# A change to a kernel

A Trainium2 kernel in Tile. Each change is traced through the code before it is run; then its result is given, and at the end why.

## The inputs

From the reference program:

~~~python
D_MODEL = 1024
BATCH = 1
SEQ = 256
DEPTH = 2
CTX_LEN = 256
GRID_W = 64
N_MIXERS = 2
N_HEADS = 8
HEAD_DIM = 64
V_DIM = 2 * HEAD_DIM
QK_WIDTH = N_HEADS * 2 * HEAD_DIM
V_WIDTH = N_HEADS * V_DIM
ROPE_THETA = 10000.0
ROPE_PAIRS = HEAD_DIM // 4
N_FOURIER_GROUPS = 4
FOURIER_GROUP = D_MODEL // N_FOURIER_GROUPS
D_FF = 2816
N_MOD = 9
Q_BLOCK = 128
EPS = 1e-6
N_ATTN_LAYERS = (DEPTH + N_MIXERS - 1) // N_MIXERS
N_FOURIER_LAYERS = DEPTH // N_MIXERS
DEPTH_2 = 1
CHUNK = 64
SB_BLOCK = 128
SB_HEADS = 8
SB_HEAD_DIM = 64
SB_WIDTH = SB_HEADS * SB_HEAD_DIM
RET_HEADS = 8
RET_QK_DIM = 64
RET_V_DIM = 128
RET_QK_WIDTH = RET_HEADS * RET_QK_DIM
RET_V_WIDTH = RET_HEADS * RET_V_DIM
IN_COLS = 3 * SB_WIDTH + 2 * RET_QK_WIDTH + 2 * RET_V_WIDTH
N_BRANCHES = 2
ROPE_BASE = 10000.0
N_GROUPS = 4
EXPERTS_PER_GROUP = 4
N_EXPERTS = N_GROUPS * EXPERTS_PER_GROUP
TOP_K_IN_GROUP = 2
D_FF_EXPERT = 512
_drawn_inputs = setup_inputs
def setup_inputs(seed=0):
    out = dict(first_inputs(seed))
    for name, value in second_inputs(seed + 1).items():
        if name != "x":
            out[name + "_2"] = value
    return out
def setup_inputs(seed=0):
    import zlib
    import numpy as np
    out = dict(_drawn_inputs(seed))
    spreads = {}
    factors = {'attn_q_g': 3.68,
     'attn_k_g': 4.026,
     'attn_lam_q1': 3.816,
     'attn_lam_k1': 5.071,
     'attn_lam_q2': 3.929,
     'attn_lam_k2': 8.0,
     'norm_mix_g_2': 2.679,
     'b_gate_2': 6.304,
     'ret_norm_g_2': 5.062,
     'norm_ffn_g_2': 3.184,
     'b_group_router_2': 4.149,
     'b_expert_router_2': 4.061,
     'norm_final_g_2': 2.841}
    for name, (base, spread) in spreads.items():
        noise = np.random.default_rng([zlib.crc32(name.encode()), seed]).standard_normal(out[name].shape)
        drawn = base * np.exp(spread * noise) if base else spread * noise
        out[name] = __import__('jax').numpy.asarray(drawn.astype(out[name].dtype))
    for name, factor in factors.items():
        out[name] = (out[name] * factor).astype(out[name].dtype)
    return out
~~~

## The kernel

This version passes the check below. Parts that the changes do not touch are left out, as marked.

~~~python
import math
from contextlib import ExitStack
import concourse.bass as bass
from concourse import mybir
from concourse.bass import MemoryType
F32 = mybir.dt.float32
F32R = mybir.dt.float32r
I32 = mybir.dt.int32
AF = mybir.ActivationFunctionType
ALU = mybir.AluOpType
AX = mybir.AxisListType
P = 128
D = 1024
KD = D // P
T = 256
DFF = 2816
KF = DFF // P
NH = 8
EPS = 1e-6
# ... lines 20 to 22 left out
NSLOT = NE * CAP
LAMBDA_INIT = 0.8 - 0.6 * math.exp(-0.3 * 0)
class Body:
    def __init__(self, tc, A, out, stop=None, dbg=None):
        self.tc, self.nc, self.A, self.out = tc, tc.nc, A, out
        self.stop, self.dbg = stop, dbg
    def split(self, hi, lo, src):
        nc = self.nc
        nc.scalar.copy(hi, src)
        nc.vector.tensor_tensor(lo, src, hi.bitcast(F32), op=ALU.subtract)
    def raw_unit(self, src, shape):
        n = 1
        for s in shape[1:]:
            n *= s
        t = self.wp.tile([P, 2048], F32, name="raw", tag="raw", bufs=self.raw_bufs)
        v = t[:, :n]
        if len(shape) == 3:
            v = v.rearrange("p (k c) -> p k c", c=shape[2])
        elif len(shape) == 4:
            v = v.rearrange("p (k a c) -> p k a c", a=shape[2], c=shape[3])
        if len(shape) == 4:
            for a in range(shape[2]):
                self.nc.sync.dma_start(v[:, :, a], src[:, :, a])
        else:
            self.nc.sync.dma_start(v, src)
        return t[:, :n]
    def split_unit(self, src, shape):
        raw = self.raw_unit(src, shape)
        n = raw.shape[1]
        hi = self.wp.tile([P, 2048], F32R, name="whi", tag="whi", bufs=self.split_bufs)[:, :n]
        lo = self.wp.tile([P, 2048], F32R, name="wlo", tag="wlo", bufs=self.split_bufs)[:, :n]
        self.split(hi, lo, raw)
        c = n // shape[1]
        return [x.rearrange("p (k c) -> p k c", c=c) for x in (hi, lo)]
    def three(self, out, wh, wl, xh, xl, start, stop, weights_move=False):
        mm = self.nc.tensor.matmul
        for n, (w, x) in enumerate(((wh, xh), (wh, xl), (wl, xh))):
# ... lines 60 to 66 stand in the diff
        self.nc.tensor.transpose(out, in_, self.ident)
# ... lines 68 to 112 stand in the diff
        whos = [0, 1] if ys else [0]
        acc = {w: wp.tile([P, 512], F32, name=f"macc{w}", bufs=1) for w in whos}
        for u in range(2):
            raw = self.raw_unit(self.wmod[layer][:, u * 4:u * 4 + 4, j * 512:(j + 1) * 512], (P, 4, 512))
            raw = raw.rearrange("p (k c) -> p k c", c=512)
            for k in range(4):
                kk = 4 * u + k
                for w in whos:
                    s = self.silc[:, kk, w:w + 1]
                    if kk == 0:
                        nc.vector.tensor_scalar(acc[w], raw[:, k], s, None, op0=ALU.mult)
                    else:
                        nc.vector.scalar_tensor_tensor(acc[w], raw[:, k], s, acc[w], op0=ALU.mult, op1=ALU.add)
        ps = self.smtile("mod")
        for w in whos:
            for f in range(4):
                nc.tensor.matmul(ps[:, 4 * w + f:4 * w + f + 1], acc[w][:, f * P:(f + 1) * P], self.ones_col,
                                 start=w == 0 and f == 0, stop=w == whos[-1] and f == 3, skip_group_check=True)
        o = grp * 8 + half * 4
        for w in whos:
            nc.vector.tensor_tensor(self.modc[layer, w][:, o:o + 4], ps[:, 4 * w:4 * w + 4],
                                    self.bmod[layer][:, o:o + 4], op=ALU.add)
    def mod_chunk_pe(self, layer, j):
        nc, wp = self.nc, self.wp
        grp, half = divmod(j, 2)
        ps = self.mmtile("modp")
        for u in range(2):
            raw = self.raw_unit(self.wmod[layer][:, u * 4:u * 4 + 4, j * 512:(j + 1) * 512], (P, 4, 512))
            raw = raw.rearrange("p (k c) -> p k c", c=512)
            for k in range(4):
                nc.tensor.matmul(ps[32 * k:32 * k + 32, :], self.silc32[:, 4 * u + k, :], raw[:, k],
                                 start=u == 0, stop=u == 1, tile_position=(0, 32 * k), skip_group_check=True)
        part = wp.tile([P, 512], F32, name="mpart", tag="macc0", bufs=1)
        nc.scalar.copy(part, ps)
        p2 = self.smtile("mod")
        for f in range(4):
            nc.tensor.matmul(p2[:, 2 * f:2 * f + 2], part[:, f * P:(f + 1) * P], self.modsel,
                             start=f == 0, stop=f == 3, skip_group_check=True)
        o = grp * 8 + half * 4
        v = p2[:, 0:8].rearrange("p (f w) -> p w f", w=2)
        for w in range(2):
            nc.vector.tensor_tensor(self.modc[layer, w][:, o:o + 4], v[:, w], self.bmod[layer][:, o:o + 4],
                                    op=ALU.add)
    def mod_scale(self, layer, w, n):
        t = self.acols[layer, w, n]
        g = (3 * n + 1) * 8
        self.nc.vector.scalar_tensor_tensor(t, self.modc[layer, w][:, g:g + 8], 1.0,
                                            self.ng[:, (layer * 3 + n) * 8:(layer * 3 + n) * 8 + 8],
                                            op0=ALU.add, op1=ALU.mult)
    def mod_half(self, layer, w, n):
        g = (3 * n + 2) * 8
        v = self.modc[layer, w][:, g:g + 8]
# ... lines 165 to 182 stand in the diff
        for part in parts:
            hid = []
            for blk in range(part // 2):
                c0 = (f0 + 2 * blk) * P
                if N == T:
                    pair = [self.mmtile("gu") for _ in range(2)]
                    acc = lambda a, j: pair[j][:, a * T:(a + 1) * T]
                else:
                    pair = [[self.mmtile("gu") for _ in range(2)] for _ in range(2)]
# ... lines 192 to 204 stand in the diff
                    hf = wk.tile([P, N], F32, name="hf", bufs=2)
                    nc.vector.tensor_tensor(hf, acc(1, j), sg, op=ALU.mult)
                    h = wk.tile([P, 2, N], F32R, name="hid", bufs=parts[0] + 1)
                    self.split(h[:, 0], h[:, 1], hf)
                    hid.append(h)
                self.fill()
            for half in range(2):
                if N == T:
                    banks = [self.mmtile("dn") for _ in range(2)]
                    acc = lambda d: banks[d // 2][:, (d % 2) * T:(d % 2 + 1) * T]
                else:
                    banks = [self.mmtile("dn") for _ in range(4)]
                    acc = lambda d: banks[d][:, :]
                k0 = 0
                while k0 < part:
                    nk = min(4, part - k0)
                    wh, wl = self.split_unit(dn[:, f0 + k0:f0 + k0 + nk, half * 512:half * 512 + 512], (P, nk, 512))
                    order = [(d, k) for d in range(4) for k in range(nk)]
                    for d, k in order:
                        s = slice(d * P, (d + 1) * P)
                        h = hid[k0 + k]
                        self.three(acc(d), wh[:, k, s], wl[:, k, s], h[:, 0], h[:, 1],
                                   start=k0 + k == 0 and (d % 2 == 0 or N != T), stop=k0 + k == part - 1)
                    k0 += nk
                for d in range(4):
                    dd = half * 4 + d
                    for w, r in enumerate(res):
                        nc.vector.scalar_tensor_tensor(r[:, dd], acc(d)[:, w * T:(w + 1) * T],
                                                       self.mcol(layer, w, 3 * n + 2, dd), r[:, dd],
# ... lines 234 to 251 stand in the diff
            acc = lambda d: banks[d // 2][:, (d % 2) * T:(d % 2 + 1) * T]
        else:
            banks = [self.mmtile("fm") for _ in range(4)]
            acc = lambda d: banks[d][:, :]
        for u in range(nk // 4):
            wh, wl = self.split_unit(wv[:, 4 * u:4 * u + 4], (P, 4, 512))
            for d2 in range(2):
                for k in range(4):
                    for d in (2 * d2, 2 * d2 + 1):
                        kk = 4 * u + k
                        s = slice(d * P, (d + 1) * P)
                        self.three(acc(d), wh[:, k, s], wl[:, k, s], rhs(kk, 0), rhs(kk, 1),
                                   start=kk == 0 and (d % 2 == 0 or N != T), stop=kk == nk - 1)
        for d in range(4):
            done(d, acc(d))
    def chunk_tm(self, wv, lhs, nt, done):
        banks = [self.mmtile("tm") for _ in range(nt)]
        for u in range(2):
            wh, wl = self.split_unit(wv[:, 4 * u:4 * u + 4], (P, 4, 512))
            for t in range(nt):
                for k in range(4):
                    kk = 4 * u + k
                    self.three(banks[t], wh[:, k], wl[:, k], lhs(kk, 0, t), lhs(kk, 1, t),
                               start=kk == 0, stop=kk == KD - 1, weights_move=True)
        for t in range(nt):
            done(t, banks[t])
    def run(self):
        tc, nc, A = self.tc, self.nc, self.A
        with ExitStack() as ctx:
# ... lines 281 to 290 stand in the diff
                    return self.dump()
                self.block2()
                if self.stop:
                    return self.dump()
            if self.stop == "b2":
                return
            self.moe()
    def dump(self):
        self.nc.sync.dma_start(self.dbg.rearrange("(k p) t -> p k t", p=P), self.xT)
# ... lines 300 to 314 stand in the diff
        nc.vector.memset(self.mhalf, -0.5)
        ps = self.smtile("crow")
# ... lines 317 to 350 stand in the diff
            t = cp.tile([P, 72], F32, name=f"bmod{l}")
            p_ = self.smtile("bm")
            nc.tensor.transpose(p_[:, 0:72], bm[l], self.ident[:72, :72])
            nc.vector.tensor_copy(t, p_[:, 0:72])
            self.bmod.append(t)
        self.vc = cp.tile([P, nv], F32, name="vcols")
        p_ = self.smtile("vr")
        nc.tensor.transpose(p_[:, 0:nv], vr[:nv], self.ident[:nv, :nv])
        nc.vector.tensor_copy(self.vc, p_[:, 0:nv])
        self.ng = self.vc[:, 0:48]
        self.modc, self.acols = {}, {}
# ... lines 362 to 367 stand in the diff
    def vcol(self, name, k=0):
        o = self.voff[name] + k
        return self.vc[:, o:o + 1]
    def lam_rows(self):
# ... lines 372 to 378 stand in the diff
            nc.vector.scalar_tensor_tensor(j, r[:, 2 * n, :], 1.0, r[:, 2 * n + 1, :], op0=ALU.mult, op1=ALU.mult,
                                           accum_out=s[:, n:n + 1])
        self.lams = s
    def lam_col(self):
        nc, cp = self.nc, self.cp
        e = cp.tile([1, 2], F32, name="lame")
        nc.scalar.activation(e, self.lams, AF.Exp)
        n = cp.tile([1, 1], F32, name="lamn")
        nc.vector.tensor_tensor(n, e[:, 1:2], e[:, 0:1], op=ALU.subtract)
        nc.vector.tensor_scalar(n, n, -LAMBDA_INIT, None, op0=ALU.add)
        one = cp.tile([1, P], F32, name="lamo")
        nc.vector.memset(one, 1.0)
        ps = self.smtile("lam")
        nc.tensor.matmul(ps[:, 0:1], one, n, start=True, stop=True)
        t = cp.tile([P, 1], F32, name="nlam")
        nc.vector.tensor_copy(t, ps[:, 0:1])
        return t
    def layers(self):
        tc, nc, A = self.tc, self.nc, self.A
        with ExitStack() as c0:
# ... lines 399 to 408 stand in the diff
                            p_ = self.mmtile("xt")
                            for k in range(4):
                                o = t * D + (4 * q + k) * P
# ... lines 412 to 466 stand in the diff
        tc, nc, A = self.tc, self.nc, self.A
        wk = c0.enter_context(tc.tile_pool(name="att", bufs=1))
        def const(name, shape):
            t = wk.tile(list(shape), F32, name=name)
            nc.sync.dma_start(t, A[name])
            return t
        sin = const("asin", (P, T))
# ... lines 474 to 477 left out
        b64 = const("b64", (P, 2))
        tabs = {}
        for n in ("qg", "kg"):
# ... lines 481 to 485 left out
        subg = wk.tile([P, 1], F32, name="subg8")
        nc.vector.tensor_scalar(subg, self.vcol("subg"), 1.0 - LAMBDA_INIT, None, op0=ALU.mult)
# ... lines 488 to 490 left out
        h = wk.tile([P, 2, KD, 2 * T], F32R, name="hbig", tag="hbig")
        for w, r in enumerate((self.xT, self.yT)):
            self.norm(lambda k: r[:, k], lambda k: self.acols[0, w, 1][:, k:k + 1],
# ... lines 494 to 498 left out
        def rope(raw, n, dst_t):
# ... lines 500 to 502 left out
            t1 = wk.tile([P, T], F32, name="ro1", tag="w256", bufs=7)
            nc.vector.tensor_tensor(t1, raw, ct, op=ALU.mult)
            t2 = wk.tile([P, T], F32, name="ro2", tag="w256", bufs=7)
            nc.vector.tensor_tensor(t2, rot[:, :T], sin, op=ALU.mult)
            nc.vector.tensor_tensor(dst_t, t1, t2, op=ALU.add)
        def rstds(sq, nt):
            s = self.smtile("ss")
# ... lines 510 to 512 left out
            ms = wk.tile([P, 8], F32, name="ms8", bufs=2)
# ... lines 514 to 517 left out
        def k_done(c):
            def f(d, ap):
                hd = 4 * c + d
                raw = wk.tile([P, 2 * T], F32, name="kraw", tag="w512", bufs=5)
                nc.scalar.copy(raw, ap)
                sq = wk.tile([P, 2 * T], F32, name="ksq", tag="w512", bufs=5)
                nc.vector.tensor_tensor(sq, raw, raw, op=ALU.mult)
                r = rstds(sq, 4)
                rx = wk.tile([P, 8, 64], F32, name="rx", tag="w512", bufs=5)
                nc.vector.tensor_copy(rx, r.unsqueeze(2).to_broadcast([P, 8, 64]))
                rb = self.smtile("rb")
                for t in range(4):
                    lh = rx[:, 2 * t:2 * t + 2].rearrange("p a b -> p (a b)")
                    nc.tensor.matmul(rb[:, t * P:(t + 1) * P], lh, self.ident, start=t == 0, stop=t == 3,
                                     skip_group_check=True)
                t3 = wk.tile([P, T], F32, name="ro3", tag="w256", bufs=7)
                rope(raw[:, :T], "kg", t3)
                nc.vector.tensor_tensor(kT[:, hd, :T], t3, rb[:, :T], op=ALU.mult)
                nc.vector.scalar_tensor_tensor(kT[:, hd, T:], raw[:, T:], self.vcol("kg"), rb[:, T:],
                                               op0=ALU.mult, op1=ALU.mult)
            return f
        def q_done(c):
            def f(d, ap):
                hd = 4 * c + d
                raw = wk.tile([P, 2 * T], F32, name="kraw", tag="w512", bufs=5)
                nc.scalar.copy(raw[:, :T], ap)
                sq = wk.tile([P, 2 * T], F32, name="ksq", tag="w512", bufs=5)
                nc.vector.tensor_tensor(sq[:, :T], raw[:, :T], raw[:, :T], op=ALU.mult)
                r = rstds(sq, 2)
                nc.vector.tensor_scalar(rq8[:, hd], r[:, 0:4], 0.125, None, op0=ALU.mult)
                rope(raw[:, :T], "qg", qT[:, hd])
            return f
        for c in range(2):
            self.chunk_fm(wq[:, :, D + 512 * c:D + 512 * c + 512], lambda k, hl: h[:, hl, k, :], 2 * T, k_done(c))
            self.chunk_fm(wq[:, :, 512 * c:512 * c + 512], lambda k, hl: h[:, hl, k, :T], T, q_done(c))
        def scores(hd, aT):
# ... lines 554 to 560 stand in the diff
                    nc.vector.reduce_max(mx, ps, axis=AX.X)
                    sc = rq8[:, hd, 2 * t + c:2 * t + c + 1]
                    nb = wk.tile([P, 1], F32, name="nb", bufs=3)
                    nc.vector.tensor_scalar(nb, mx, sc, -1.0, op0=ALU.mult, op1=ALU.mult)
                    e = wk.tile([P, 2 * T], F32, name="pex", tag="w512", bufs=5)
                    nc.scalar.activation(e, ps, AF.Exp, scale=sc, bias=nb, accum_out=sm[:, c:c + 1])
                    ex.append(e)
                r = wk.tile([P, 2], F32, name="rsm", bufs=2)
                nc.vector.reciprocal(r, sm)
                nc.vector.tensor_tensor(r[:, 1:2], r[:, 1:2], nlam, op=ALU.mult)
                a = wk.tile([P, 2 * T], F32, name="amat", tag="w512", bufs=5)
                nc.vector.tensor_scalar(a, ex[0], r[:, 0:1], None, op0=ALU.mult)
                nc.vector.scalar_tensor_tensor(a, ex[1], r[:, 1:2], a, op0=ALU.mult, op1=ALU.add)
                tp = self.smtile("atp")
                for kt in range(4):
                    self.transpose(tp[:, kt * P:(kt + 1) * P], a[:, kt * P:(kt + 1) * P])
# ... lines 577 to 587 stand in the diff
                          lambda t, ap, c=c: nc.scalar.copy(v[:, t, c * 512:(c + 1) * 512], ap))
# ... lines 589 to 599 stand in the diff
            nc.scalar.activation(sq, po[:, :T], AF.Square)
            s = self.smtile("ss")
            for t in range(2):
                nc.tensor.matmul(s[:, t:t + 1], sq[:, t * P:(t + 1) * P], od, start=t == 0, stop=t == 1,
                                 skip_group_check=True)
            ms = wk.tile([P, 8], F32, name="ms8", bufs=2)
            nc.vector.tensor_scalar(ms[:, :2], s[:, :2], EPS, None, op0=ALU.add)
            r = wk.tile([P, 8], F32, name="rs8", bufs=2)
            self.pow_rsqrt(r[:, :2], ms[:, :2])
            rb = self.bcast_cols(r, 2)
            of = wk.tile([P, T], F32, name="of", tag="w256", bufs=7)
            nc.vector.tensor_tensor(of, ob, rb[:, :T], op=ALU.mult)
            self.split(oT[:, 0, hd, :T], oT[:, 1, hd, :T], of)
        self.project(A["attn_w_o"][0], lambda k, hl: oT[:, hl, k, :T], lambda d: self.mcol(0, 0, 5, d))
    def fourier(self):
        tc, nc, A = self.tc, self.nc, self.A
        with tc.tile_pool(name="fou", bufs=1) as wk:
# ... lines 617 to 619 left out
            self.split(dft[0], dft[1], raw)
            h = wk.tile([P, 2, KD, T], F32R, name="hT")
            self.norm(lambda k: self.xT[:, k], lambda k: self.acols[1, 0, 1][:, k:k + 1],
                      lambda k: self.mcol(1, 0, 3, k), lambda k, hl: h[:, hl, k], wk)
            X = wk.tile([P, 2, 2, 4, 512], F32R, name="X")
            for g in range(4):
                for t in range(2):
                    ps = self.mmtile("f1")
# ... lines 628 to 633 left out
            for g in range(4):
                for e in range(2):
                    ps = self.mmtile("f2")
# ... lines 637 to 646 left out
    def block2(self):
        tc, nc, A = self.tc, self.nc, self.A
        with tc.tile_pool(name="b2", bufs=1) as wk:
            def const(name, shape):
                t = wk.tile(list(shape), F32, name=name)
                nc.sync.dma_start(t, A[name])
                return t
# ... lines 654 to 662 left out
            h = wk.tile([P, 2, KD, T], F32R, name="hT", tag="h16", bufs=1)
# ... lines 664 to 677 left out
            def qk(ps, q, k, hd):
                s = slice(64 * (hd % 2), 64 * (hd % 2) + 64)
                b = hd // 2
                mm = nc.tensor.matmul
# ... lines 682 to 684 left out
            def stick(hd):
# ... lines 686 to 700 left out
                mm = nc.tensor.matmul
# ... lines 702 to 711 left out
            def stick_pair(b):
                po = self.mmtile("sbo")
                for i in range(2):
                    hd = 2 * b + i
# ... lines 716 to 718 left out
                    mm = nc.tensor.matmul
# ... lines 720 to 727 left out
                def f(d, ap):
                    n = 4 * c + d
                    nc.scalar.activation(gt[:, n], ap, AF.Exp, scale=-1.0, bias=nbg[:, n:n + 1])
                    nc.gpsimd.tensor_scalar(gt[:, n], gt[:, n], 1.0, None, op0=ALU.add)
                    nc.vector.reciprocal(gt[:, n], gt[:, n])
# ... lines 733 to 743 left out
            def rot_done(dst, scale):
                def f(d, ap):
                    raw = wk.tile([P, T], F32, name="rraw", tag="w256", bufs=8)
                    nc.scalar.activation(raw, ap, AF.Copy, scale=scale)
                    rp = self.smtile("rrot")
                    nc.tensor.matmul(rp[:, :T], rperm, raw, start=True, stop=True)
                    t1 = wk.tile([P, T], F32, name="rt1", tag="w256", bufs=8)
                    nc.gpsimd.tensor_tensor(t1, raw, rcos, op=ALU.mult)
                    t2 = wk.tile([P, T], F32, name="rt2", tag="w256", bufs=8)
                    nc.vector.tensor_tensor(t2, rp[:, :T], rsin, op=ALU.mult)
                    nc.vector.tensor_tensor(dst[:, d], t1, t2, op=ALU.add)
# ... lines 755 to 764 left out
                    nc.gpsimd.tensor_scalar(rg[:, n], rg[:, n], self.vcol("ret", n), None, op0=ALU.mult)
# ... lines 766 to 769 left out
            for hd in range(NH):
                s_ = self.mmtile("rs")
# ... lines 772 to 776 left out
                po = self.mmtile("ro")
# ... lines 778 to 786 left out
                ss = self.smtile("ss")
# ... lines 788 to 809 left out
        tc, nc, A = self.tc, self.nc, self.A
        mm = nc.tensor.matmul
# ... lines 812 to 814 left out
            def const(name, shape):
                t = wk.tile(list(shape), F32, name=name)
                nc.sync.dma_start(t, A[name])
                return t
# ... lines 819 to 918 left out
            S = wk.tile([P, 2, NSLOT], F32R, name="S")
# ... lines 920 to 1087 left out
    A = {k: nc.dram_tensor(f"in_{k}_dram", s, F32, kind="ExternalInput").ap() for k, s in shapes.items()}
# ... lines 1089 to 1102 left out
~~~

## The check

Each version is built for the chip and then run in the instruction-level simulator with its race detector on. The run must end, and the outputs must be finite and agree with the reference within bounds. A version can fail by a data race, a semaphore race, a deadlock, NaN or inf, wrong values, a read of memory that it has not written, or a refusal by the build. The simulator fills memory that was never written with NaN and refuses most reads of bytes that still belong to an earlier tile. Tile gives a tile its slot at its first write; tiles of one tag take their slots in the order in which the code first writes them, while other ready work may be reordered; a deadlock over slots is found when the kernel is built.

## Change 1, to the kernel above

~~~diff
--- before.py
+++ after.py
@@ -60,7 +60,9 @@
             a, b = (x, w) if weights_move else (w, x)
             mm(out, a, b, start=start and n == 0, stop=stop and n == 2, skip_group_check=True)
     def mmtile(self, name="mm"):
-        return self.ps.tile([P, 512], F32, name=name, tag="mm", bufs=6)
+        return self.ps.tile([P, 512], F32, name=name, tag="mm", bufs=4)
+    def attile(self, name="at"):
+        return self.ps.tile([P, 512], F32, name=name, tag="at", bufs=2)
     def smtile(self, name="sm"):
         return self.ps.tile([P, 512], F32, name=name, tag="sm", bufs=2)
     def transpose(self, out, in_):
@@ -68,45 +70,52 @@
     def pow_rsqrt(self, out, ms):
         n = ms.shape[1]
         self.nc.gpsimd.tensor_tensor(out, ms, self.mhalf[:, :n], op=ALU.pow)
-    def rstd_bcast(self, squares, ntok, wk):
-        nc = self.nc
-        nt = ntok // P
-        ss = self.smtile("ss")
-        for k in range(KD):
-            sq = squares(k)
-            for t in range(nt):
-                nc.tensor.matmul(ss[:, t:t + 1], sq[:, t * P:(t + 1) * P], self.ones_col,
-                                 start=k == 0 and t == 0, stop=k == KD - 1 and t == nt - 1,
-                                 skip_group_check=True)
-        ms = wk.tile([P, 4], F32, name="ms", bufs=2)
-        nc.vector.tensor_scalar(ms[:, :nt], ss[:, :nt], 1.0 / D, EPS, op0=ALU.mult, op1=ALU.add)
-        r = wk.tile([P, 4], F32, name="rs", bufs=2)
-        self.pow_rsqrt(r[:, :nt], ms[:, :nt])
-        return self.bcast_cols(r, nt)
     def bcast_cols(self, r, nt):
         rb = self.smtile("rb")
         for t in range(nt):
             self.nc.tensor.matmul(rb[:, t * P:(t + 1) * P], r[:, t:t + 1].to_broadcast([P, P]),
                                   self.ident, start=t == 0, stop=t == nt - 1, skip_group_check=True)
         return rb
-    def norm(self, src, acol, bcol, dst, wk, keep=None, tag=None, nb=3):
+    def rstd(self, src, wk, tag=None, nb=3):
         nc = self.nc
-        def squares(k):
+        nt = T // P
+        sqs, acc = [], None
+        for k in range(KD):
             s = wk.tile([P, T], F32, name="sq", tag=tag or "sq", bufs=nb)
             nc.scalar.activation(s, src(k), AF.Square)
-            return s
-        rb = self.rstd_bcast(squares, T, wk)
+            if k == 0:
+                acc = s
+            elif k < KD - 2:
+                nc.gpsimd.tensor_tensor(acc, acc, s, op=ALU.add)
+            else:
+                sqs.append(s)
+        ss = self.smtile("ss")
+        sqs = [acc] + sqs
+        for n, s in enumerate(sqs):
+            for t in range(nt):
+                nc.tensor.matmul(ss[:, t:t + 1], s[:, t * P:(t + 1) * P], self.ones_col,
+                                 start=n == 0 and t == 0, stop=n == len(sqs) - 1 and t == nt - 1,
+                                 skip_group_check=True)
+        ms = wk.tile([P, 2], F32, name="ms", bufs=2)
+        nc.vector.tensor_scalar(ms, ss[:, :nt], 1.0 / D, EPS, op0=ALU.mult, op1=ALU.add)
+        r = wk.tile([P, 2], F32, name="rs", bufs=2)
+        self.pow_rsqrt(r, ms)
+        return self.bcast_cols(r, nt)
+    def norm(self, src, acol, bcol, dst, wk, keep=None, tag=None, nb=3, rb=None):
+        nc = self.nc
+        if rb is None:
+            rb = self.rstd(src, wk, tag, nb)
         for k in range(KD):
+            t = keep(k) if keep else wk.tile([P, T], F32, name="nt", tag=tag or "nt", bufs=nb)
+            nc.vector.scalar_tensor_tensor(t, src(k), acol(k), rb[:, :T], op0=ALU.mult, op1=ALU.mult)
+            if dst is None:
+                continue
             if bcol is None:
-                t2 = keep(k) if keep else wk.tile([P, T], F32, name="nt2", tag=tag or "nt2", bufs=nb)
-                nc.vector.scalar_tensor_tensor(t2, src(k), acol(k), rb[:, :T], op0=ALU.mult, op1=ALU.mult)
+                self.split(dst(k, 0), dst(k, 1), t)
             else:
-                t1 = wk.tile([P, T], F32, name="nt1", tag=tag or "nt1", bufs=nb)
-                nc.vector.tensor_tensor(t1, src(k), rb[:, :T], op=ALU.mult)
-                t2 = wk.tile([P, T], F32, name="nt2", tag=tag or "nt2", bufs=nb)
-                nc.gpsimd.tensor_scalar(t2, t1, acol(k), bcol(k), op0=ALU.mult, op1=ALU.add)
-            if dst is not None:
-                self.split(dst(k, 0), dst(k, 1), t2)
+                nc.scalar.activation(dst(k, 0), t, AF.Identity, bias=bcol(k))
+                nc.vector.scalar_tensor_tensor(dst(k, 1), t, bcol(k), dst(k, 0).bitcast(F32),
+                                               op0=ALU.add, op1=ALU.subtract)
     def mod_chunk(self, layer, j, ys):
         nc, wp = self.nc, self.wp
         grp, half = divmod(j, 2)
@@ -165,18 +174,18 @@
         self.nc.vector.tensor_scalar(v, v, 0.5, None, op0=ALU.mult)
     def mcol(self, layer, w, grp, k):
         return self.modc[layer, w][:, grp * 8 + k:grp * 8 + k + 1]
-    def fill(self, n=1):
-        for _ in range(n):
-            if self.fillers:
-                self.fillers.pop(0)()
-    def ffn(self, layer, n, w_gu, w_d, ys, wk, parts, hT):
+    def fill(self):
+        if self.fillers:
+            for f in self.fillers.pop(0):
+                f()
+    def ffn(self, layer, n, w_gu, w_d, ys, wk, parts, hT, rbs=(None, None)):
         nc = self.nc
         N = 2 * T if ys else T
         res = [self.xT, self.yT] if ys else [self.xT]
         for w, r in enumerate(res):
             self.norm(lambda k: r[:, k], lambda k: self.acols[layer, w, n][:, k:k + 1],
                       lambda k: self.mcol(layer, w, 3 * n, k),
-                      lambda k, hl: hT[:, hl, k, w * T:(w + 1) * T], wk)
+                      lambda k, hl: hT[:, hl, k, w * T:(w + 1) * T], wk, rb=rbs[w])
         gu = w_gu.rearrange("(k p) (a f) -> p k a f", p=P, a=2)
         dn = w_d.rearrange("(f p) c -> p f c", p=P)
         f0 = 0
@@ -192,13 +201,15 @@
                     acc = lambda a, j: pair[j][a][:, :]
                 for u in range(2):
                     wh, wl = self.split_unit(gu[:, 4 * u:4 * u + 4, :, c0:c0 + 256], (P, 4, 2, 256))
-                    for j in range(2):
-                        for k in range(4):
-                            kk = 4 * u + k
-                            for a in range(2):
-                                s = slice(a * 256 + j * P, a * 256 + (j + 1) * P)
-                                self.three(acc(a, j), wh[:, k, s], wl[:, k, s], hT[:, 0, kk, :N], hT[:, 1, kk, :N],
-                                           start=kk == 0 and (a == 0 or N != T), stop=kk == KD - 1)
+                    order = [(j, k) for j in range(2) for k in range(4)]
+                    if u == 0:
+                        order = [(j, k) for k in range(4) for j in range(2)]
+                    for j, k in order:
+                        kk = 4 * u + k
+                        for a in range(2):
+                            s = slice(a * 256 + j * P, a * 256 + (j + 1) * P)
+                            self.three(acc(a, j), wh[:, k, s], wl[:, k, s], hT[:, 0, kk, :N], hT[:, 1, kk, :N],
+                                       start=kk == 0 and (a == 0 or N != T), stop=kk == KD - 1)
                 for j in range(2):
                     sg = wk.tile([P, N], F32, name="sg", bufs=2)
                     nc.scalar.activation(sg, acc(0, j), AF.Silu)
@@ -234,18 +245,31 @@
                                                        op0=ALU.mult, op1=ALU.add)
                 self.fill()
             f0 += part
-    def project(self, w, rhs, gate, nk=KD):
+    def project(self, w, rhs, gate):
         nc = self.nc
         wv = w.rearrange("(k p) c -> p k c", p=P)
-        for half in range(2):
-            def done(d, ap, half=half):
-                dd = half * 4 + d
-                if gate is None:
-                    nc.vector.tensor_tensor(self.xT[:, dd], ap, self.xT[:, dd], op=ALU.add)
-                else:
-                    nc.vector.scalar_tensor_tensor(self.xT[:, dd], ap, gate(dd), self.xT[:, dd],
-                                                   op0=ALU.mult, op1=ALU.add)
-            self.chunk_fm(wv[:, :, half * 512:(half + 1) * 512], rhs, T, done, nk)
+        banks = [self.mmtile("pr") for _ in range(4)]
+        for u in range(2):
+            for half in range(2):
+                wh, wl = self.split_unit(wv[:, 4 * u:4 * u + 4, half * 512:(half + 1) * 512], (P, 4, 512))
+                for d2 in range(2):
+                    for k in range(4):
+                        for d in (2 * d2, 2 * d2 + 1):
+                            kk = 4 * u + k
+                            s = slice(d * P, (d + 1) * P)
+                            b = banks[2 * half + d2][:, (d % 2) * T:(d % 2 + 1) * T]
+                            self.three(b, wh[:, k, s], wl[:, k, s], rhs(kk, 0), rhs(kk, 1),
+                                       start=kk == 0 and d % 2 == 0, stop=kk == KD - 1)
+                    if u == 0:
+                        continue
+                    for d in (2 * d2, 2 * d2 + 1):
+                        dd = half * 4 + d
+                        b = banks[2 * half + d2][:, (d % 2) * T:(d % 2 + 1) * T]
+                        if gate is None:
+                            nc.vector.tensor_tensor(self.xT[:, dd], b, self.xT[:, dd], op=ALU.add)
+                        else:
+                            nc.vector.scalar_tensor_tensor(self.xT[:, dd], b, gate(dd), self.xT[:, dd],
+                                                           op0=ALU.mult, op1=ALU.add)
     def chunk_fm(self, wv, rhs, N, done, nk=KD):
         if N == T:
             banks = [self.mmtile("fm") for _ in range(2)]
@@ -281,10 +305,8 @@
             self.ctx = ctx
             self.cp = ctx.enter_context(tc.tile_pool(name="const", bufs=1))
             self.ps = ctx.enter_context(tc.tile_pool(name="psum", bufs=1, space=MemoryType.PSUM))
-            with tc.tile_pool(name="rows", bufs=1) as self.rp:
-                self.setup()
             with ExitStack() as c2:
-                self.raw_bufs, self.split_bufs = 5, 3
+                self.raw_bufs, self.split_bufs = 4, 3
                 self.wp = c2.enter_context(tc.tile_pool(name="w", bufs=1))
                 self.layers()
                 if self.stop:
@@ -300,15 +322,41 @@
     def setup(self):
         nc, A, cp = self.nc, self.A, self.cp
         dma = nc.sync.dma_start
-        def const(name, shape):
-            t = cp.tile(list(shape), F32, name=name)
-            dma(t, A[name])
-            return t
-        self.ident = const("ident", (P, P))
-        rows = self.rp.tile([16, P], F32, name="crows")
+        dma2 = nc.gpsimd.dma_start
+        rp = self.rp
+        rows = rp.tile([16, P], F32, name="crows")
         dma(rows[0:8], A["c"].rearrange("o (k p) -> (o k) p", p=P))
         dma(rows[8:16], A["c_ctx"].rearrange("(k p) -> k p", p=P))
-        self.modsel = const("modsel", (P, 2))
+        self.ident = cp.tile([P, P], F32, name="ident")
+        dma(self.ident, A["ident"])
+        bm = []
+        vr = rp.tile([107, P], F32, name="vrows")
+        self.voff = {}
+        o = 0
+        for name, n, ap in (
+            ("ng", 48, A["norm_g"].rearrange("l n (k p) -> (l n k) p", p=P)),
+            ("nmix", 8, A["norm_mix_g_2"].rearrange("l (k p) -> (l k) p", p=P)),
+            ("nffn", 8, A["norm_ffn_g_2"].rearrange("l (k p) -> (l k) p", p=P)),
+            ("ret", 8, A["ret_norm_g_2"].rearrange("l (k p) -> (l k) p", p=P)),
+            ("bgate", 16, A["b_gate_2"].rearrange("l (k p) -> (l k) p", p=P)),
+            ("subg", 1, A["attn_sub_g"]),
+        ):
+            dma2(vr[o:o + n], ap)
+            self.voff[name] = o
+            o += n
+            if name == "ng":
+                self.modsel = cp.tile([P, 2], F32, name="modsel")
+                dma2(self.modsel, A["modsel"])
+                for l in range(2):
+                    r = rp.tile([72, P], F32, name=f"bmrows{l}")
+                    dma2(r, A["b_mod"][l].rearrange("(r p) -> r p", p=P))
+                    bm.append(r)
+        for name, src in (("qg", "attn_q_g"), ("kg", "attn_k_g")):
+            dma2(vr[o:o + 1, 0:64], A[src])
+            dma2(vr[o:o + 1, 64:128], A[src])
+            self.voff[name] = o
+            o += 1
+        nv = o
         self.ones_col = cp.tile([P, 1], F32, name="ones_col")
         nc.vector.memset(self.ones_col, 1.0)
         self.mhalf = cp.tile([P, 64], F32, name="mhalf")
@@ -317,34 +365,9 @@
         nc.tensor.transpose(ps[:, 0:16], rows, self.ident[:16, :16])
         self.silc = cp.tile([P, 8, 2], F32, name="silc")
         nc.scalar.activation(self.silc, ps[:, 0:16].rearrange("p (w k) -> p k w", w=2), AF.Silu)
-        self.silc32 = cp.tile([P, 8, 32], F32, name="silc32")
+        self.silc32 = rp.tile([P, 8, 32], F32, name="silc32")
         nc.vector.memset(self.silc32, 0.0)
         nc.vector.tensor_copy(self.silc32[:, :, 0:2], self.silc)
-        bm = []
-        for l in range(2):
-            r = self.rp.tile([72, P], F32, name=f"bmrows{l}")
-            dma(r, A["b_mod"][l].rearrange("(r p) -> r p", p=P))
-            bm.append(r)
-        vr = self.rp.tile([107, P], F32, name="vrows")
-        o = 0
-        self.voff = {}
-        for name, n, ap in (
-            ("ng", 48, A["norm_g"].rearrange("l n (k p) -> (l n k) p", p=P)),
-            ("nmix", 8, A["norm_mix_g_2"].rearrange("l (k p) -> (l k) p", p=P)),
-            ("nffn", 8, A["norm_ffn_g_2"].rearrange("l (k p) -> (l k) p", p=P)),
-            ("ret", 8, A["ret_norm_g_2"].rearrange("l (k p) -> (l k) p", p=P)),
-            ("bgate", 16, A["b_gate_2"].rearrange("l (k p) -> (l k) p", p=P)),
-            ("subg", 1, A["attn_sub_g"]),
-        ):
-            dma(vr[o:o + n], ap)
-            self.voff[name] = o
-            o += n
-        for name, src in (("qg", "attn_q_g"), ("kg", "attn_k_g")):
-            dma(vr[o:o + 1, 0:64], A[src])
-            dma(vr[o:o + 1, 64:128], A[src])
-            self.voff[name] = o
-            o += 1
-        nv = o
         self.xT = cp.tile([P, KD, T], F32, name="xT")
         self.bmod = []
         for l in range(2):
@@ -362,6 +385,8 @@
         for l, w in ((0, 0), (0, 1), (1, 0)):
             self.modc[l, w] = cp.tile([P, 72], F32, name=f"modc{l}{w}")
             for n in range(3):
+                if (w, n) == (1, 2):
+                    continue
                 self.acols[l, w, n] = cp.tile([P, 8], F32, name=f"acol{l}{w}{n}")
         self.wmod = [A["w_mod"][l].rearrange("(k p) c -> p k c", p=P) for l in range(2)]
         self.lam_rows()
@@ -372,7 +397,7 @@
         nc, A, cp = self.nc, self.A, self.cp
         r = self.rp.tile([1, 4, 64], F32, name="lamr")
         for n, name in enumerate(("attn_lam_q1", "attn_lam_k1", "attn_lam_q2", "attn_lam_k2")):
-            nc.sync.dma_start(r[:, n, :], A[name])
+            nc.gpsimd.dma_start(r[:, n, :], A[name])
         s = cp.tile([1, 2], F32, name="lams")
         j = self.rp.tile([1, 64], F32, name="lamj")
         for n in range(2):
@@ -399,10 +424,10 @@
             yp = c0.enter_context(tc.tile_pool(name="y", bufs=1))
             self.yp = yp
             self.yT = yp.tile([P, 2, KD, T], F32, name="yv", tag="yv")[:, 0]
-            with ExitStack() as c1:
-                wk = c1.enter_context(tc.tile_pool(name="f1", bufs=1))
-                stage = {}
-                for w, (name, dst) in enumerate((("x", self.xT), ("ctx", self.yT))):
+            rbs = []
+            with tc.tile_pool(name="rows", bufs=1, side="right") as self.rp:
+                self.setup()
+                for name, dst in (("x", self.xT), ("ctx", self.yT)):
                     st = self.raw_unit(A[name][0].rearrange("(t p) d -> p t d", p=P), (P, 2, D))
                     for t in range(2):
                         for q in range(2):
@@ -412,55 +437,47 @@
                                 self.transpose(p_[:, k * P:(k + 1) * P], st[:, o:o + P])
                             eng = nc.vector.tensor_copy if (t + q) % 2 else nc.scalar.copy
                             eng(dst[:, 4 * q:4 * q + 4, t * P:(t + 1) * P], p_.rearrange("p (k t) -> p k t", k=4))
-                for j in range(4):
+                for r in (self.xT, self.yT):
+                    rb = self.rstd(lambda k: r[:, k], self.rp)
+                    sb = self.wp.tile([P, T], F32, name="rb0", tag=f"macc{len(rbs)}", bufs=1)
+                    nc.vector.tensor_copy(sb, rb[:, :T])
+                    rbs.append(sb)
+                for j in (2, 3, 0, 1):
                     self.mod_chunk_pe(0, j)
-                for w in range(2):
-                    self.mod_scale(0, w, 0)
-                def seq(layer, js, ys, post=()):
-                    out = []
-                    for j in js:
-                        out.append(lambda j=j: self.mod_chunk(layer, j, ys))
-                    def last(f=out[-1]):
-                        f()
-                        for g in post:
-                            g()
-                    out[-1] = last
-                    return out
-                f = []
-                f += seq(0, (4, 5), True, [lambda: self.mod_half(0, 0, 0), lambda: self.mod_half(0, 1, 0)])
-                f += seq(0, (6, 7), True)
-                f += seq(0, (8, 9), True, [lambda: self.mod_scale(0, 0, 1), lambda: self.mod_scale(0, 1, 1)])
-                f += seq(0, (10, 11), False)
-                f += seq(0, (12, 13), False)
-                f += seq(0, (14, 15), False, [lambda: self.mod_scale(0, 0, 2)])
-                f += seq(0, (16, 17), False, [lambda: self.mod_half(0, 0, 2)])
-                f += seq(1, (0, 1), False)
-                f += seq(1, (2, 3), False, [lambda: self.mod_scale(1, 0, 0)])
-                g = seq(1, (4, 5), False, [lambda: self.mod_half(1, 0, 0)])
-                g += seq(1, (6, 7), False)
-                g += seq(1, (8, 9), False, [lambda: self.mod_scale(1, 0, 1)])
-                g += seq(1, (10, 11), False)
-                g += seq(1, (12, 13), False)
-                g += seq(1, (14, 15), False, [lambda: self.mod_scale(1, 0, 2)])
-                g += seq(1, (16, 17), False, [lambda: self.mod_half(1, 0, 2)])
-                self.fillers = f
+                    if j == 3:
+                        for w in range(2):
+                            self.mod_scale(0, w, 0)
+            M = lambda l, j, ys=False: lambda: self.mod_chunk(l, j, ys)
+            H = lambda l, w, n: lambda: self.mod_half(l, w, n)
+            S = lambda l, w, n: lambda: self.mod_scale(l, w, n)
+            first = [
+                [M(0, 4, True)], [M(0, 5, True), H(0, 0, 0), H(0, 1, 0)], [M(0, 6, True)], [M(0, 7, True)],
+                [M(0, 8, True)], [M(0, 9, True), S(0, 0, 1), S(0, 1, 1)],
+                [M(0, 10), M(0, 11)], [M(0, 12), M(0, 13)], [M(0, 14), M(0, 15), S(0, 0, 2)],
+                [M(0, 16), M(0, 17), H(0, 0, 2)], [M(1, 0)], [M(1, 1)], [M(1, 2)], [M(1, 3), S(1, 0, 0)],
+                [M(1, 4)], [M(1, 5), H(1, 0, 0)],
+            ]
+            second = [[], [M(1, 6)], [], [M(1, 7)], [], [M(1, 8)], [], [M(1, 9), S(1, 0, 1)], [], [M(1, 10)], [M(1, 11)]]
+            third = [[], [M(1, 12)], [], [M(1, 13)], [], [M(1, 14)], [], [M(1, 15), S(1, 0, 2)], [], [M(1, 16)],
+                     [M(1, 17), H(1, 0, 2)]]
+            self.fillers = first
+            with tc.tile_pool(name="f1", bufs=1) as wk:
                 hT = wk.tile([P, 2, KD, 2 * T], F32R, name="hT")
-                self.ffn(0, 0, A["ffn1_w_gu"][0], A["ffn1_w_d"][0], True, wk, (8, 8, 6), hT)
-                self.fill(len(self.fillers))
+                self.ffn(0, 0, A["ffn1_w_gu"][0], A["ffn1_w_d"][0], True, wk, (8, 8, 6), hT, rbs)
             if self.stop == "f1":
                 return
             self.attention(c0)
         if self.stop == "attn":
             return
-        self.fillers = g
-        for layer, n, name in ((0, 2, "ffn2"), (1, 0, "ffn1"), (1, 1, "fourier"), (1, 2, "ffn2")):
+        for layer, n, name, fill in ((0, 2, "ffn2", second), (1, 0, "ffn1", third), (1, 1, "fourier", []),
+                                     (1, 2, "ffn2", [])):
             if n == 1:
                 self.fourier()
             else:
+                self.fillers = fill
                 with tc.tile_pool(name=f"f{layer}{n}", bufs=1) as wk:
                     hT = wk.tile([P, 2, KD, T], F32R, name="hT")
                     self.ffn(layer, n, A[f"{name}_w_gu"][layer], A[f"{name}_w_d"][layer], False, wk, (22,), hT)
-                    self.fill(len(self.fillers))
             if self.stop == f"{layer}{name}":
                 return
     def attention(self, c0):
@@ -554,7 +571,7 @@
             for t in range(2):
                 ex, sm = [], wk.tile([P, 2], F32, name="smx", bufs=2)
                 for c in range(2):
-                    ps = self.mmtile("sc")
+                    ps = self.attile("sc")
                     s = slice(64 * c, 64 * c + 64)
                     nc.tensor.matmul(ps, qT[s, hd, t * P:(t + 1) * P], kT[s, hd, :], start=True, stop=True)
                     mx = wk.tile([P, 1], F32, name="mx", bufs=3)
@@ -577,11 +594,11 @@
                 nc.scalar.copy(aT[:, :, t * P:(t + 1) * P], tp.rearrange("p (k t) -> p k t", k=4))
         aTs = {}
         def sc_step(hd):
-            aTs[hd] = wk.tile([P, 4, T], F32, name="aT", bufs=2)
+            aTs[hd] = wk.tile([P, 4, T], F32, name="aT", bufs=4)
             scores(hd, aTs[hd])
         v = self.yp.tile([P, 4, D], F32, name="yv", tag="yv")
-        sc_step(0)
-        sc_step(1)
+        for hd in range(4):
+            sc_step(hd)
         for c in range(2):
             self.chunk_tm(wq[:, :, 2 * D + 512 * c:2 * D + 512 * c + 512],
                           lambda k, hl, t: h[:, hl, k, t * P:(t + 1) * P], 4,
@@ -589,11 +606,11 @@
         oT = wk.tile([P, 2, KD, 2 * T], F32R, name="oT", tag="hbig")
         for hd in range(NH):
             aT = aTs[hd]
-            po = self.mmtile("av")
+            po = self.attile("av")
             for kt in range(4):
                 nc.tensor.matmul(po[:, :T], v[:, kt, hd * P:(hd + 1) * P], aT[:, kt], start=kt == 0, stop=kt == 3)
-            if hd + 2 < NH:
-                sc_step(hd + 2)
+            if hd + 4 < NH:
+                sc_step(hd + 4)
             ob = wk.tile([P, T], F32, name="ob", tag="w256", bufs=7)
             nc.scalar.activation(ob, po[:, :T], AF.Copy, scale=subg)
             sq = wk.tile([P, T], F32, name="osq", tag="w256", bufs=7)
~~~

### Trace

1. The diff, hunk by hunk.
   - PSUM: tag "mm" goes 6 to 4, and a new tag "at" gets 2; "sm" stays 2.
   - `rstd_bcast` becomes `rstd`: squares are summed on gpsimd, with tiles of tag "sq". `norm` takes `rb=`, uses one tile "nt", and writes hi and lo directly.
   - `fill` pops lists; `ffn` takes `rbs`; the order of the u == 0 gate/up matmuls changes.
   - `project` is unrolled over 4 "mm" banks and loses `nk`.
   - `setup` moves into `layers`, inside pool "rows" with side="right". `raw_bufs` goes 5 to 4, DMAs move to gpsimd, `silc32` moves to `rp`, and `acols[0, 1, 2]` is dropped.
   - `layers`: two `rstd` results are kept in `self.wp` as "rb0" with tag `macc{len(rbs)}`, bufs=1. Then come the `mod_chunk_pe` calls and new filler lists.
   - Attention: "sc" and "av" use `attile`; "aT" goes 2 to 4 bufs; four score steps run ahead.

2. PSUM banks. 4 + 2 + 2 = 8 tiles of [P, 512] F32, 2 KiB each, which is all 8 banks. The largest groups printed are `pair` with N = 2T (2 x 2 = 4), `banks` "dn" (4), `chunk_fm` (4), `chunk_tm` with nt = 4 (4) and `project` (4). Each fits in 4. In `k_done` the bank of d = 0 is freed by `nc.scalar.copy(raw, ap)`, so even if the left-out lines of `rope` take an "mm" tile, a slot becomes free. Left-out users in the MoE part cannot be counted.

3. `rstd` slots. Tag "sq", nb = 3: k = 0 becomes `acc` and stays live. k = 1..5 pass through the two other slots, each read by `nc.gpsimd.tensor_tensor(acc, acc, s, op=ALU.add)`. k = 6 and 7 are appended, giving acc + 2 = 3 live tiles. These are all read by the ss matmuls, which need no further sq tile. The operands are SBUF, legal for gpsimd. Closed.

4. `norm`. For k = 0: t = src * acol * rb, hi = t + bcol by Identity into F32R, lo = (t + bcol) - hi. The arithmetic is the old one: the old code formed (src * rb) * acol + bcol and split it. VectorE has at most one PSUM tensor input here, `rb`; acol is a pointer scalar. With `rb` from `rbs`, every input lies in SBUF. Closed.

5. Is anything in `project` cleared at the wrong time? Bank 2*half+d2 gets kk = 0, even d, n = 0 with start set. The odd d follows without start, onto columns whose bits were just cleared. Later units (u = 1) never set start. The Trainium skill (PSUM page) states that a first matmul clears the whole bank for the written quadrants and that later writes overwrite where the bit is clear. Each bank sees one clear. Drain happens only at u = 1, after kk = 7. Closed. Whether a left-out caller passed `nk` cannot be seen.

6. Moved setup. `self.silc32` lies in `rp`; its readers are the `mod_chunk_pe` calls, all indented inside `with ... as self.rp`. `vr`, `bm` and `lamr` are read by `setup`, inside too. `self.wp` exists before `self.layers()`. `acols[0, 1, 2]` would be written by `mod_scale(0, 1, 2)`, which no filler list contains.

7. Who owns the slots of "rb0"? The lines are:
   `sb = self.wp.tile([P, T], F32, name="rb0", tag=f"macc{len(rbs)}", bufs=1)`
   `nc.vector.tensor_copy(sb, rb[:, :T])`
   `rbs.append(sb)`
   First trip: `len(rbs)` = 0, tag "macc0". Second trip: `len(rbs)` = 1, tag "macc1". Each tag has one slot, and the copy is its first write, so both slots are taken.

8. Does anything want "macc0" before rbs[0] is finished with? Next runs `for j in (2, 3, 0, 1): self.mod_chunk_pe(0, j)`. Inside it `wp` is `self.wp` and
   `part = wp.tile([P, 512], F32, name="mpart", tag="macc0", bufs=1)`
   `nc.scalar.copy(part, ps)`
   takes the same pool and the same tag with one slot. For j = 2, the first trip, the copy into `part` needs the slot that rbs[0] holds.

9. When is rbs[0] released? A release depends on all accessors of the tile. Besides its writer, the readers are in `ffn(0, 0, ...)`, which receives `rbs` and passes `rb=rbs[w]` to `norm`. There, for k = 0..7: `nc.vector.scalar_tensor_tensor(t, src(k), acol(k), rb[:, :T], ...)`. With w = 0 this reads `acols[0, 0, 0]`.

10. Can those readers be scheduled before `part`? `acols[0, 0, 0]` is written by `mod_scale(0, 0, 0)`, called after j = 3. It reads `self.modc[0, 0][:, 8:16]`, because g = (3*0 + 1)*8 = 8. Those columns come from `mod_chunk_pe(0, 2)` (grp 1, half 0, o = 8) and `mod_chunk_pe(0, 3)` (o = 12). Both write `modc` from `p2`, whose matmuls use `part[:, f * P:(f + 1) * P]` as an operand. So:
    - the norm read of rbs[0] needs acols[0, 0, 0];
    - that needs modc columns 8..15;
    - those need `part` of j = 2;
    - `part` needs slot "macc0";
    - the slot needs the norm read of rbs[0] to be over.

    The cycle is closed by true data dependencies. Reordering of other ready work cannot break it.

11. Could the difference in shape separate the two tiles? rb0 is [P, 256] and mpart is [P, 512]; tiles of one tag share slots of the largest size, so they stay in the same slot. Could mpart be written first? Tiles of one tag are first written in code order, and rb0 comes first. No `mod_chunk_pe` would wait for "macc1", since mpart uses only macc0; its next user is `mod_chunk` in a filler, after the norm.

12. Attention. `po` holds one "at" slot across `sc_step(hd + 4)`. Its readers, `ob` and the Square on ScalarE, need only w256 tiles and not the scores. The scores can also turn through the other slot, each `ps` freed by its Exp. For "aT", hd = 0..3 fill four slots, and hd = 4 reuses the one read by the `av` matmuls of hd = 0, traced just before. No cycle there.

13. Fillers. `first` has 16 entries against 4 + 4 + 3 blocks plus 6 halves = 17 fills. `second` and `third` have 11 entries against 11 + 2 = 13. The gate halves of (0, 5) run at the second block, before the first down drain. In space, raw loses 8 KiB and aT gains 2 x 4 KiB, while 1 KiB of `silc32` leaves the const pool. The attention peak does not grow.

14. Weighing. The only fault found is the single "macc0" slot, held by rbs[0] across the `mod_chunk_pe` calls that rbs[0]'s own readers depend on. It holds on every schedule, and slot deadlocks are found at build, before any value could be wrong. The forecast is a deadlock in tile allocation, first met at the write of `mpart` for j = 2.

Verdict before the run: it deadlocks (chance of passing: 3 in 100).

### Result

The version deadlocked.

~~~text
DeadlockException: Deadlock detected!
Tile mpart_276 (needed by I-277, InstTensorCopy from kernel.py::155) is waiting for a slot of tag 'macc0' of pool 'w' (bufs=1); all of that tag's slots are held by rb0_224.
Tile macc1_551 (needed by I-555, InstTensorScalarPtr from kernel.py::132) is waiting for a slot of tag 'macc1' (without tag= or offset=, a tile's tag is its name) of pool 'w' (bufs=1); all of that tag's slots are held by rb0_261.
Tile whi_645 (needed by I-647, InstTensorCopy from kernel.py::31) is waiting for a slot of tag 'whi' (without tag= or offset=, a tile's tag is its name) of pool 'w' (bufs=3); all of that tag's slots are held by whi_429, whi_484, whi_590.
Tile raw_723 (needed by I-724, InstDMACopy from kernel.py::47) is waiting for a slot of tag 'raw' (without tag= or offset=, a tile's tag is its name) of pool 'w' (bufs=4); all of that tag's slots are held by raw_552, raw_562, raw_642, raw_713.
If the tiles on a line above must be live at the same time, raise bufs= for their tag or give some of them another tag.
  line 1117, in kernel: build(nc, {k: a.shape for k, a in arrays.items()})
  line 1108, in build: with _tile.TileContext(nc) as tc:
~~~

## Trying a fix

Steps 7 to 10 found this fault: `mpart_276` is the `part` of j = 2, and `rb0_224` is rbs[0] in the one slot of `macc0`. The waits for `macc1`, `whi` and `raw` follow from it. `part` needs its own slot; `self.rp` is open for every printed call.

~~~diff
--- before.py
+++ after.py
@@ -152,5 +152,5 @@
                 nc.tensor.matmul(ps[32 * k:32 * k + 32, :], self.silc32[:, 4 * u + k, :], raw[:, k],
                                  start=u == 0, stop=u == 1, tile_position=(0, 32 * k), skip_group_check=True)
-        part = wp.tile([P, 512], F32, name="mpart", tag="macc0", bufs=1)
+        part = self.rp.tile([P, 512], F32, name="mpart", bufs=1)
         nc.scalar.copy(part, ps)
         p2 = self.smtile("mod")
~~~

With its own tag in "rows", `part` no longer waits for rbs[0], so the scale for the norm can be formed, and the norm frees `macc0` and `macc1` for the fillers. The pool grows by 2 KiB per partition, before "f1" opens, and the attention peak is unchanged. The remaining risk is a fault that the deadlock hid, most likely a left-out MoE or block2 user needing more than four "mm" slots or a removed helper. Chance of passing: 82 in 100.

The patched version passed the check.

The run confirms that a slot of its own for `part` clears all four waits, and that the left-out users feared in the forecast fit; the patched version was not run on a chip. The patch cures the fault for the check and keeps the whole change. It gives up 2 KiB per partition in "rows", and successive chunks still share one `part` slot, as before. A tag of its own for "rb0" was another place to mend, untested.

## Why change 1 failed

The deciding rule, given by the message and by the checker's stated behaviour, is that tiles live together under one tag need enough bufs: a single slot cannot serve a later tile on which the earlier tile's last reader depends.

The `mpart` line also stands in the kernel before change 1. There the norm read `rb` from PSUM, and no long-lived tile held the slot.

On a chip. The build stops while the instructions are being ordered, so no program exists and nothing reaches a chip.

The trace in hindsight. Steps 7 to 10 decided it and hold: both tiles on one tag, then the dependency back from the norm through `acols[0, 0, 0]` to `part` of chunk 2. Step 11's reading of "macc1" as no cycle of its own fits: the patched version leaves rb0 on "macc1" and still builds. That run also settles the open doubts of steps 2 and 5, four "mm" banks with the left-out users and the callers of `project` without `nk`, and it bears out step 12 on the two "at" slots. Steps 2 and 5 had said openly that they met left-out lines.

To carry over. When a result is parked under a tag that other code uses, find the later first write that will need its slot and check that no reader of the parked tile depends on that write.
